# Moving the odd low pieces of the first normalisation from Pool to VectorE for half 0, and widening the first scale's column sums to a full PSUM bank

A Trainium2 kernel in raw Bass, reviewed for correctness before it was run.

## The reference

~~~python
import math
import jax, jax.numpy as jnp
from jax import lax
import numpy as np
D_MODEL = 1024
BATCH = 1
SEQ = 1024
DEPTH = 1
GLA_HEADS = 4
GLA_DK = 64
GLA_DV = 128
GLA_RANK = 16
GLA_TAU = 16.0
GLA_CHUNK = 16
DIFF_HEADS = 4
DIFF_DH = 64
DIFF_DV = 2 * DIFF_DH
Q_BLOCK = 128
ALIBI_MAX_BIAS = 8.0
D_FF = 2816
EPS = 1e-6
N_BRANCH = 2
N_MOD = 9
GLA_KW = GLA_HEADS * GLA_DK
GLA_VW = GLA_HEADS * GLA_DV
DIFF_QW = DIFF_HEADS * 2 * DIFF_DH
DIFF_VW = DIFF_HEADS * DIFF_DV
IN_SIZES = (GLA_KW, GLA_KW, GLA_VW, GLA_VW, GLA_RANK, DIFF_QW, DIFF_QW, DIFF_VW, N_BRANCH * D_MODEL)
IN_COLS = GLA_KW * 2 + GLA_VW * 2 + GLA_RANK + DIFF_QW * 2 + DIFF_VW + N_BRANCH * D_MODEL
kernel_name = "hybrid_gla_diffattn_macaron_adaln"
def split_points(sizes):
    pts, acc = [], 0
    for s in sizes[:-1]:
        acc += s
        pts.append(acc)
    return pts
def rmsnorm(x, g):
    xf = x.astype(jnp.float32)
    y = xf * lax.rsqrt(jnp.mean(xf * xf, axis=-1, keepdims=True) + EPS)
    return (y * g.astype(jnp.float32)).astype(x.dtype)
def modulate(xn, shift, scale):
    return xn * (1.0 + scale[:, None, :]) + shift[:, None, :]
def swiglu(x, w_in, w_out):
    g, u = jnp.split(x @ w_in, 2, axis=-1)
    return (jax.nn.silu(g) * u) @ w_out
def gla(q, k, v, a_low, w2, b2):
    B, S, _ = q.shape
    C = GLA_CHUNK
    N = S // C
    f32 = jnp.float32
    log_a = jax.nn.log_sigmoid((a_low @ w2 + b2).astype(f32)) / GLA_TAU
    def chunks(t, d):
        return t.reshape(B, N, C, GLA_HEADS, d).transpose(0, 3, 1, 2, 4).astype(f32)
    qc = chunks(q, GLA_DK) * (GLA_DK ** -0.5)
    kc = chunks(k, GLA_DK)
    vc = chunks(v, GLA_DV)
    b = jnp.cumsum(chunks(log_a, GLA_DK), axis=3)
    b_last = b[:, :, :, -1:, :]
    causal = jnp.tril(jnp.ones((C, C), dtype=bool))
    diff = b[:, :, :, :, None, :] - b[:, :, :, None, :, :]
    decay = jnp.exp(jnp.where(causal[:, :, None], diff, -jnp.inf))
    scores = jnp.einsum('bhntk,bhnsk,bhntsk->bhnts', qc, kc, decay)
    o_intra = jnp.einsum('bhnts,bhnsv->bhntv', scores, vc)
    kv = jnp.einsum('bhnck,bhncv->nbhkv', kc * jnp.exp(b_last - b), vc)
    chunk_decay = jnp.exp(b_last[:, :, :, 0, :]).transpose(2, 0, 1, 3)
    def step(state, inp):
        dec, kvn = inp
        return dec[..., None] * state + kvn, state
    s0 = jnp.zeros((B, GLA_HEADS, GLA_DK, GLA_DV), f32)
    _, s_prev = lax.scan(step, s0, (chunk_decay, kv))
    o_inter = jnp.einsum('bhnck,nbhkv->bhncv', qc * jnp.exp(b), s_prev)
    o = o_intra + o_inter
    return o.transpose(0, 2, 3, 1, 4).reshape(B, S, GLA_HEADS, GLA_DV).astype(v.dtype)
def diff_attention(q, k, v, lq1, lk1, lq2, lk2, lam_init):
    B, S, _ = q.shape
    H = DIFF_HEADS
    f32 = jnp.float32
    q = q.reshape(B, S, H, 2, DIFF_DH).transpose(0, 2, 3, 1, 4) * (DIFF_DH ** -0.5)
    k = k.reshape(B, S, H, 2, DIFF_DH).transpose(0, 2, 3, 1, 4)
    v = v.reshape(B, S, H, DIFF_DV).transpose(0, 2, 1, 3)
    lam = (jnp.exp(jnp.sum(lq1.astype(f32) * lk1.astype(f32)))
           - jnp.exp(jnp.sum(lq2.astype(f32) * lk2.astype(f32))) + lam_init)
    slopes = jnp.exp2(-ALIBI_MAX_BIAS * jnp.arange(1, H + 1, dtype=f32) / H)
    NB = S // Q_BLOCK
    qb = q.reshape(B, H, 2, NB, Q_BLOCK, DIFF_DH).transpose(3, 0, 1, 2, 4, 5)
    kpos = jnp.arange(S)
    def block(args):
        qi, i = args
        qpos = i * Q_BLOCK + jnp.arange(Q_BLOCK)
        rel = (qpos[:, None] - kpos[None, :]).astype(f32)
        s = jnp.einsum('bhiqd,bhikd->bhiqk', qi, k).astype(f32)
        s = s - slopes[None, :, None, None, None] * rel
        s = jnp.where(rel >= 0, s, -jnp.inf)
        p = jax.nn.softmax(s, axis=-1)
        a = p[:, :, 0] - lam * p[:, :, 1]
        return jnp.einsum('bhqk,bhkv->bhqv', a.astype(v.dtype), v)
    o = lax.map(block, (qb, jnp.arange(NB)))
    return o.transpose(1, 0, 3, 2, 4).reshape(B, S, H, DIFF_DV)
def token_mixer(u, w_in, gla_alpha_w2, gla_alpha_b, gla_head_norm,
                diff_lq1, diff_lk1, diff_lq2, diff_lk2, diff_head_norm,
                w_branch_a, w_branch_b, w_out, lam_init):
    B, S, _ = u.shape
    proj = u @ w_in
    gq, gk, gv, gr, ga, dq, dk, dv, gates = jnp.split(proj, split_points(IN_SIZES), axis=-1)
    ya = gla(gq, gk, gv, ga, gla_alpha_w2, gla_alpha_b)
    ya = rmsnorm(ya, gla_head_norm) * jax.nn.silu(gr).reshape(B, S, GLA_HEADS, GLA_DV)
    ya = ya.reshape(B, S, GLA_VW) @ w_branch_a
    yb = diff_attention(dq, dk, dv, diff_lq1, diff_lk1, diff_lq2, diff_lk2, lam_init)
    yb = rmsnorm(yb, diff_head_norm) * (1.0 - lam_init)
    yb = yb.reshape(B, S, DIFF_VW) @ w_branch_b
    g_a, g_b = jnp.split(jax.nn.sigmoid(gates), N_BRANCH, axis=-1)
    return (g_a * ya + g_b * yb) @ w_out
def setup_inputs(seed: int = 0) -> dict:
    key = jax.random.key(seed)
    ks = jax.random.split(key, 24)
    L, D = DEPTH, D_MODEL
    nrm = jax.random.normal
    def gain(k, n):
        return 1.0 + 0.02 * nrm(k, (L, n), jnp.float32)
    return {
        "x": nrm(ks[0], (BATCH, SEQ, D), jnp.float32),
        "c": nrm(ks[1], (BATCH, D), jnp.float32),
        "w_ada": nrm(ks[2], (L, D, N_MOD * D), jnp.float32) * (0.5 * D ** -0.5),
        "b_ada": 0.02 * nrm(ks[3], (L, N_MOD * D), jnp.float32),
        "ffn1_norm": gain(ks[4], D),
        "ffn1_w_in": nrm(ks[5], (L, D, 2 * D_FF), jnp.float32) * D ** -0.5,
        "ffn1_w_out": nrm(ks[6], (L, D_FF, D), jnp.float32) * D_FF ** -0.5,
        "mix_norm": gain(ks[7], D),
        "w_in": nrm(ks[8], (L, D, IN_COLS), jnp.float32) * D ** -0.5,
        "gla_alpha_w2": nrm(ks[9], (L, GLA_RANK, GLA_KW), jnp.float32) * GLA_RANK ** -0.5,
        "gla_alpha_b": 0.1 * nrm(ks[10], (L, GLA_KW), jnp.float32),
        "gla_head_norm": gain(ks[11], GLA_DV),
        "diff_lq1": 0.1 * nrm(ks[12], (L, DIFF_DH), jnp.float32),
        "diff_lk1": 0.1 * nrm(ks[13], (L, DIFF_DH), jnp.float32),
        "diff_lq2": 0.1 * nrm(ks[14], (L, DIFF_DH), jnp.float32),
        "diff_lk2": 0.1 * nrm(ks[15], (L, DIFF_DH), jnp.float32),
        "diff_head_norm": gain(ks[16], DIFF_DV),
        "w_branch_a": nrm(ks[17], (L, GLA_VW, D), jnp.float32) * GLA_VW ** -0.5,
        "w_branch_b": nrm(ks[18], (L, DIFF_VW, D), jnp.float32) * DIFF_VW ** -0.5,
        "w_out": nrm(ks[19], (L, D, D), jnp.float32) * D ** -0.5,
        "ffn2_norm": gain(ks[20], D),
        "ffn2_w_in": nrm(ks[21], (L, D, 2 * D_FF), jnp.float32) * D ** -0.5,
        "ffn2_w_out": nrm(ks[22], (L, D_FF, D), jnp.float32) * D_FF ** -0.5,
        "final_norm": 1.0 + 0.02 * nrm(ks[23], (D,), jnp.float32),
    }
def reference(x, c, w_ada, b_ada, ffn1_norm, ffn1_w_in, ffn1_w_out, mix_norm, w_in,
              gla_alpha_w2, gla_alpha_b, gla_head_norm, diff_lq1, diff_lk1, diff_lq2,
              diff_lk2, diff_head_norm, w_branch_a, w_branch_b, w_out, ffn2_norm,
              ffn2_w_in, ffn2_w_out, final_norm):
    h = x
    c_act = jax.nn.silu(c)
    for l in range(DEPTH):
        lam_init = 0.8 - 0.6 * math.exp(-0.3 * l)
        mod = c_act @ w_ada[l] + b_ada[l]
        (sh1, sc1, gt1, sh2, sc2, gt2, sh3, sc3, gt3) = jnp.split(mod, N_MOD, axis=-1)
        u = modulate(rmsnorm(h, ffn1_norm[l]), sh1, sc1)
        h = h + 0.5 * gt1[:, None, :] * swiglu(u, ffn1_w_in[l], ffn1_w_out[l])
        u = modulate(rmsnorm(h, mix_norm[l]), sh2, sc2)
        m = token_mixer(u, w_in[l], gla_alpha_w2[l], gla_alpha_b[l], gla_head_norm[l],
                        diff_lq1[l], diff_lk1[l], diff_lq2[l], diff_lk2[l], diff_head_norm[l],
                        w_branch_a[l], w_branch_b[l], w_out[l], lam_init)
        h = h + gt2[:, None, :] * m
        u = modulate(rmsnorm(h, ffn2_norm[l]), sh3, sc3)
        h = h + 0.5 * gt3[:, None, :] * swiglu(u, ffn2_w_in[l], ffn2_w_out[l])
    return rmsnorm(h, final_norm)
_drawn_inputs = setup_inputs
def setup_inputs(seed=0):
    import zlib
    import numpy as np
    out = dict(_drawn_inputs(seed))
    spreads = {}
    factors = {'b_ada': 2.951,
     'ffn1_norm': 8.0,
     'mix_norm': 8.0,
     'gla_alpha_b': 8.0,
     'gla_head_norm': 23.342,
     'diff_lq1': 7.387,
     'diff_lk1': 3.125,
     'diff_lq2': 64.0,
     'diff_lk2': 6.233,
     'diff_head_norm': 64.0,
     'ffn2_norm': 30.442,
     'final_norm': 8.42}
    for name, (base, spread) in spreads.items():
        noise = np.random.default_rng([zlib.crc32(name.encode()), seed]).standard_normal(out[name].shape)
        drawn = base * np.exp(spread * noise) if base else spread * noise
        out[name] = __import__('jax').numpy.asarray(drawn.astype(out[name].dtype))
    for name, factor in factors.items():
        out[name] = (out[name] * factor).astype(out[name].dtype)
    return out
~~~

## The kernel before

This version passed the check below.

Parts that the change does not touch are left out, as marked.

~~~python
import numpy as np
import concourse.bass as bass
from concourse import mybir
from contextlib import ExitStack
import itertools
F32 = mybir.dt.float32
F32R = mybir.dt.float32r
I32 = mybir.dt.int32
ALU = mybir.AluOpType
ACT = mybir.ActivationFunctionType
AX = mybir.AxisListType
P = 128
D = 1024
S = 1024
KT = D // P
TT = S // P
HALF = S // 2
D_FF = 2816
FT = D_FF // P
PAIRS = FT // 2
CLASSIC = 2
LAST = FT - 1
EPS = 1e-6
N_MOD = 9
SLOTS = 3
HS_SLOTS = 2 * SLOTS
TILE_HS = 7 * (FT - CLASSIC)
DOWN_STEPS = 7 * PAIRS
FFN_HS = 8 + TILE_HS + DOWN_STEPS
GLA_H, GLA_DK, GLA_DV, GLA_RANK, GLA_TAU = 4, 64, 128, 16, 16.0
DIFF_H, DIFF_DH, DIFF_DV, ALIBI = 4, 64, 128, 8.0
LAM_INIT = 0.2
KW, VW = GLA_H * GLA_DK, GLA_H * GLA_DV
QW, DVW = DIFF_H * 2 * DIFF_DH, DIFF_H * DIFF_DV
C_GQ, C_GK, C_GV, C_GR = 0, KW, 2 * KW, 2 * KW + VW
C_GA = C_GR + VW
C_DQ = C_GA + GLA_RANK
C_DK, C_DV = C_DQ + QW, C_DQ + 2 * QW
C_GATE = C_DV + DVW
CT = KW // P
LEVELS = 7
EC = (LEVELS + 2) * P
U_GA, U_GQ, U_GK, U_GV = 0, 1, 3, 5
U_HEAD, U_BRANCH = 9, 25
U_OUT = U_BRANCH + 12
MIX_UNITS = U_OUT + KT
EARLY = 3
_order = [("gate", 0, m) for m in range(EARLY)] + [("w", 0, 0), ("gate", 0, 3), ("w", 0, 1)]
_order += [("w", _br, _i) for _br in range(2) for _i in range(0 if _br else 2, 4)]
BRANCH_UNIT = {what: U_BRANCH + n for n, what in enumerate(_order)}
MB = 0
GATES = [(0, m) for m in range(EARLY + 1, KT)] + [(1, m) for m in range(KT)]
GATE_TILES = len(GATES) // 2
VALUE_TILE = GATE_TILES
TILES = GATE_TILES + 1
LAST_RING = 7 * TILES - 3
GATE_STEPS = 5
MIX_LOADS = (MIX_UNITS + len(GATES)) // SLOTS
STEPS = 7
# ... lines 60 to 64 left out
Q_PART = 6
READS = 4 * 7
ROWS = {}
# ... lines 68 to 72 left out
N_ROWS = _n
def build_program(nc, a, out):
    ctx = ExitStack()
    with ctx:
        def sb(name, shape, dt=F32):
            return ctx.enter_context(nc.sbuf_tensor(name, shape, dt))
        def sem(name):
            return ctx.enter_context(nc.semaphore(name))
# ... lines 81 to 99 left out
        with ExitStack() as st_:
            y_parts = st_.enter_context(nc.sbuf_tensor("y_parts", [P, 4, S], F32R))
# ... lines 102 to 107 left out
        def at(st_, name, shape, dt=F32):
            return st_.enter_context(nc.sbuf_tensor(name, shape, dt))
        FRONT = 18 * 1024
# ... lines 111 to 188 left out
        def half_(hf):
            return slice(hf * HALF, (hf + 1) * HALF)
        def un_place(n, hf, k):
            return (unm if n == 1 else unf)[:, hf + 2 * (k // 4), k % 4, :]
        def block_of(hf, kappa):
# ... lines 194 to 196 left out
            return both[:, 0], both[:, 1]
        def u_place(n, hf, k):
            if n == 1:
                return u_hi[:, hf, k, :], u_lo[:, hf, k, :]
# ... lines 201 to 251 left out
        G_ROW, O_ROW = h[:, 5, :], h[:, 6, :]
        staged = [u_lo[:, j // 4, 2 * (j % 4):2 * (j % 4) + 2, :].rearrange("p a b -> p (a b)").bitcast(F32) for j in range(8)]
        staged += [staged[j] for j in (0, 1, 7, 3)]
        gate_dram = nc.dram_tensor("gate_dram", (len(GATES), P, S), F32).ap()
        h_dram = nc.dram_tensor("h_dram", (P, KT * S), F32).ap()
        hid_dram = nc.dram_tensor("hid_dram", (7, PAIRS, P, HALF), F32).ap()
        ps = [ctx.enter_context(nc.psum_tensor(f"ps{i}", [P, HALF], F32)) for i in range(8)]
# ... lines 259 to 302 left out
        wa_high = sem("wa_high")
        w_high = sem("w_high")
        w_split = sem("w_split")
        unit_done = sem("unit_done")
        ga_done = sem("ga_done")
        sq_ready = sem("sq_ready")
        sq_used = sem("sq_used")
        ln_ready = sem("ln_ready")
        rstd_ready = sem("rstd_ready")
        un_ready = sem("un_ready")
        uhi_ready = sem("uhi_ready")
        un2_ready = sem("un2_ready")
        ulo_dve = sem("ulo_dve")
        ulo_pool = sem("ulo_pool")
        ms_done = sem("ms_done")
        out_half = sem("out_half")
        silu_ready = sem("silu_ready")
        prod_ready = sem("prod_ready")
        hid_out = sem("hid_out")
        x_high = sem("x_high")
        x_ready = sem("x_ready")
        sum_pool = sem("sum_pool")
        sum_dve = sem("sum_dve")
        acc_done = sem("acc_done")
        y_ready = sem("y_ready")
        low_init = sem("low_init")
# ... lines 329 to 413 left out
        W_IN = [a["ffn1_w_in"][0], a["ffn2_w_in"][0]]
        W_OUT = [a["ffn1_w_out"][0], a["ffn2_w_out"][0]]
# ... lines 416 to 439 left out
        FILL = [("r", 0), ("r", 1), ("q", 0), ("k", 0), ("v", 0), ("v", 1), ("q", 1), ("k", 1)]
        FILL_UNIT = {"r": 0, "q": 1, "k": 2, "v": 3}
# ... lines 442 to 455 left out
        FIRST = [("k", 0), ("k", 1), ("q", 0), ("q", 1)]
# ... lines 457 to 463 left out
        X_BANK = (0, 1, 4, 5)
        GAIN_BANK = (5, 6, 7, 4)
        VALUE_BANK = {2: 0, 3: 2}
        TURN_BANK = (6, 6, 0, 2)
        Z_BANK = (4, 5, 6, 7)
        DEFERRED = 4 * TT - 4
# ... lines 470 to 479 left out
        LATE = KT - SLOTS
        by_product = [(hf, 4 * kg + j) for hf, kg in ((1, 0), (0, 1), (0, 0), (1, 1)) for j in range(4)]
        SQUARES = [by_half, by_product, [(hf, k) for k in range(LATE) for hf in range(2)] +
                   [(hf, k) for hf in range(2) for k in range(LATE, KT)], by_product]
        SQUARE_AT = [30, 33, 36, 39, 58, 60, 62, 64, 69, 69, 70, 70]
        ADD_AT = [34, 37, 40, 61, 63, 65, 70, 70, 71, 71]
        MS_AT, ROOT_AT = 71, 74
        SUM_LAG = 4
# ... lines 488 to 499 left out
        def half_added(n, hf):
            return max(add_count(n, *x) for x in added(n) if x[0] == hf)
        def piece(n, hf, k):
            return (2 * n + hf) * KT + k
        def out_res(m, hf):
# ... lines 505 to 517 left out
        POOL_LEVELS = 6
        def k_products(eng, t, c, levels):
            for l in levels:
                e = first_halves(ed[c][:, l * P:(l + 1) * P], l)
                mult = eng.tensor_tensor(e, e, first_halves(gk[c][:, tile(t)], l), ALU.mult)
            return mult
        def ada_loaded(m, k):
            if (m, k) == (1, 3):
                return quarter_rest[0], 16
            if (m, k) == (1, KT - 1):
                return quarter_rest[1], 16
            return ada_in[m * KT // 2 + k // 2], 16 if (m, k) in ((1, 2), (1, KT - 2)) else 32
        def sum_cols(m):
            if m == 1:
                return ps[6][:, KT:2 * KT]
            return ps[7 if m in (0, 3, 5, 7) else 3][:, 0:KT]
        def acc_of(m):
            if isinstance(m, int) and m < 2:
                return ada_acc01[m]
            return ada_acc
        def tile_hs(f, t):
            return f * FFN_HS + 8 + 7 * (t - CLASSIC)
        def down_hs(f, n):
            return f * FFN_HS + 8 + TILE_HS + n
        def step(f, t, what):
            pair_steps = 2 * STEPS + 4
            return pair_steps * (f * (PAIRS - 1) + t // 2 - 1) + (STEPS + 1) * (t % 2) + what
# ... lines 545 to 576 left out
        def weight_sum(engine, f, n, odd):
# ... lines 578 to 584 left out
            if which == Q_S3:
                engine.wait_ge(*quarter_loaded(f, "Q10", k))
                engine.tensor_tensor(q0, q0, q2, ALU.subtract).then_inc(done, 1)
            elif which == Q_S2:
                engine.wait_ge(*quarter_loaded(f, "Q11", k))
                engine.wait_ge(done, sum_count(f, Q_S3, k))
                engine.tensor_tensor(s2_place(k), q3, q0, ALU.subtract).then_inc(done, 1)
            elif which == Q_S1:
                engine.tensor_tensor(q2, q2, q3, ALU.add).then_inc(done, 1)
            else:
                engine.wait_ge(done, sum_count(f, Q_S2, k))
                engine.tensor_tensor(q1, q1, s2_place(k), ALU.subtract).then_inc(done, 1)
        def quarter_loaded(f, name, k):
            if name in ("Q01", "Q11") and k >= Q_PART:
# ... lines 599 to 667 left out
        T_DVE = [(what, i) for what in ("T2", "T1", "T3", "T4") for i in range(3)]
        T_POOL = [(what, 3) for what in ("T2", "T1", "T3", "T4")]
# ... lines 670 to 692 left out
        def _(sp):
# ... lines 694 to 725 left out
            def hidden_in(f, n):
                if n >= 4:
                    sp.wait_ge(x_ready, f * DOWN_STEPS + n - 3)
                sp.dma_start(x_raw[:, n % 4, :], hid_dram[n // PAIRS, n % PAIRS]).then_inc(x_in[n % 4], 16)
            def quarter_load(f, done, out_, half_m, odd, k0, k1):
                rows = W_OUT[f].rearrange("(k two p) c -> two p k c", two=2, p=P)
                sp.dma_start(out_, rows[odd][:, k0:k1, half_m * HALF:(half_m + 1) * HALF]).then_inc(done, 16)
            def down(f):
                n = tile_hs(f, LAST)
# ... lines 735 to 812 left out
            W = a["w_in"][0]
# ... lines 814 to 906 left out
        def _(pool):
            nc.gpsimd.memset(ident[:], 0.0).then_inc(const_ready, 1)
            nc.gpsimd.memset(ones[:], 1.0).then_inc(const_ready, 1)
            nc.gpsimd.memset(eps_c[:], EPS).then_inc(const_ready, 1)
            pool.wait_ge(const_ready, 3)
            nc.gpsimd.affine_select(out=ident[:], in_=ident[:], compare_op=ALU.not_equal, fill=1.0, base=0,
                                    pattern=[[-1, P]], channel_multiplier=1).then_inc(const_ready, 1)
            def select(out_, in_, pattern, base, step, op):
                nc.gpsimd.affine_select(out=out_, in_=in_, compare_op=op, fill=0.0, base=base, pattern=pattern,
                                        channel_multiplier=step).then_inc(const_ready, 1)
# ... lines 917 to 967 left out
            def low_hs(n, src):
                hi, lo = hs_place(n)
                pool.wait_ge(wa_high, wa_count(n))
                nc.gpsimd.tensor_tensor(lo, src, hi.bitcast(F32), ALU.subtract).then_inc(hs_ready, 1)
            def adds(n, first=0, last=2 * KT):
                for hf, k in SQUARES[n][first:last]:
                    if k == 0:
                        continue
                    pool.wait_ge(sq_ready, sq_count(n, hf, k))
                    c = add_count(n, hf, k)
                    if k >= 2:
                        pool.wait_ge(sq_used, c - 1)
                    nc.gpsimd.tensor_tensor(rstd[n][hf], rstd[n][hf], sq_b[n][c % 2], ALU.add).then_inc(sq_used, 1)
            def lows(n, hf, ks):
                for k in ks:
                    j = piece(n, hf, k)
                    hi, lo = u_place(n, hf, k)
                    pool.wait_ge(un2_ready, j // 2 + 1)
                    if n == 0:
                        pool.wait_ge(uhi_ready, j + 1)
                    nc.gpsimd.tensor_tensor(lo, un_place(n, hf, k), hi.bitcast(F32), ALU.subtract).then_inc(ulo_pool, 1)
            def norm(n):
                if n == 0:
                    first_low(0, 0)
                    first_low(1, 0)
                    first_low(0, 1)
                    lows(n, 0, (1,))
                    first_low(1, 1)
                    lows(n, 0, (3, 5, 7))
                elif n == 1:
                    pool.wait_ge(w_high, U_GA + 1)
                    nc.gpsimd.tensor_tensor(narrow(ga_w, 1), narrow(w_raw), narrow(ga_w).bitcast(F32),
                                            ALU.subtract).then_inc(w_split, 1)
                    lows(n, 0, (1,))
                    unit_low(1)
                    lows(n, 0, (3, 5))
                    split_unit(U_GQ + 1)
                    lows(n, 0, (7,))
                    pool.wait_ge(mod_ready, N_MOD - 1)
                    pool.wait_ge(x_ready, DOWN_STEPS)
                    nc.gpsimd.memset(low, 1.0).then_inc(low_init, 1)
                else:
                    adds(n, 0, 14)
                    classic_low(1, 0)
                    lows(n, 0, (1,))
                    classic_low(1, 1)
                    lows(n, 0, (3, 5, 7))
                    classic_low(1, 2)
                lows(n, 1, (1, 3, 5, 7))
                if n == 0:
                    classic_low(0, 2)
            def t_low(q, what, i):
                hi, lo = t_place(q, what, i)
                pool.wait_ge(thi_ready, thi_index(q, what, i))
                nc.gpsimd.tensor_tensor(lo, t_raw_place(q, what, i), hi.bitcast(F32), ALU.subtract).then_inc(tlo_pool, 1)
            def token_sums(q):
                pool.wait_ge(uhi_ready, piece(q, 1, KT - 1) + 1)
                pool.wait_ge(un2_ready, piece(q, 1, KT - 1) // 2 + 1)
                if q == 2:
                    classic_low(1, 3)
# ... lines 1028 to 1077 left out
            def gate_low_hs(n, src):
                hi, lo = gate_place(n)
                pool.wait_ge(gate_high, GATE_HIGH + n + 1)
                nc.gpsimd.tensor_tensor(lo, src, hi.bitcast(F32), ALU.subtract).then_inc(gate_low, 1)
            def gate_tile(t):
                g0, g1, u0, u1 = gate_halves(t)
# ... lines 1084 to 1148 left out
        def _(act):
# ... lines 1150 to 1154 left out
            def squares(n, first, last):
                for hf, k in SQUARES[n][first:last]:
                    h_final(n, hf, k)
                    out_ = rstd[n][hf]
                    if (hf, k) in added(n):
# ... lines 1160 to 1162 left out
                        out_ = sq_b[n][c % 2]
                    nc.scalar.activation(out_, h[:, k, half(hf)], ACT.Square).then_inc(sq_ready, 1)
            def root(n, hf):
                act.wait_ge(ms_done, 2 * n + hf - 1)
# ... lines 1167 to 1186 left out
            def norm(n, first=0, last=2 * KT):
                for hf, k in by_half[first:last]:
# ... lines 1189 to 1210 left out
                    un = un_place(n, hf, k)
                    nc.scalar.activation(u_place(n, hf, k)[0], un, ACT.Identity, bias=sh).then_inc(uhi_ready, 1)
                    if k % 2:
                        act.wait_ge(uhi_ready, j + 1)
                        nc.scalar.activation(un, un, ACT.Identity, bias=sh).then_inc(un2_ready, 1)
            def t_high(q, what, i):
                done = t_pool if i == 3 else t_dve
                act.wait_ge(done, t_index(q, "T4" if what == "T2" else what, i))
                if what == "T3":
                    t_lowered(act, q, "T1", i)
# ... lines 1221 to 1335 left out
            def ffn(f):
# ... lines 1337 to 1339 left out
                down(f)
            def copy(out_, in_, done, scale=1.0):
                nc.scalar.activation(out_, in_, ACT.Copy, scale=scale).then_inc(done, 1)
            def gate_hs(n):
                t, p = divmod(n, 7)
# ... lines 1345 to 1402 left out
            def mixer():
# ... lines 1404 to 1418 left out
                for b in range(4):
                    act.wait_ge(ez_ready, b + 1)
                    nc.scalar.activation(la_b[b], la_b[b], ACT.Ln, bias=ones[:, 0:1]).then_inc(lz_ready, 1)
                for b in range(4):
                    act.wait_ge(la_ready, b + 1)
# ... lines 1424 to 1634 left out
            def first_norm():
                act.wait_ge(scale_ready, 1)
                act.wait_ge(mod_ready, 1)
                for hf, k in by_half:
# ... lines 1639 to 1651 left out
                    else:
                        act.wait_ge(un_ready, j + 2)
                    nc.scalar.activation(u_place(0, hf, k)[0], un, ACT.Copy).then_inc(uhi_ready, 1)
            act.wait_ge(const_ready, 4)
            for t in range(TT):
                x_square(t)
                x_copy(2 * t)
                if t == 2:
                    act.wait_ge(vecT_ready, 1)
                    nc.scalar.activation(c_act[:], fm("c"), ACT.Silu).then_inc(c_ready, 1)
                    nc.scalar.preload_act_table_set("natural_log_exp_and_others")
                if t >= 4:
# ... lines 1664 to 1666 left out
            act.wait_ge(lam_ps, 1)
            nc.scalar.activation(lams[:, 2:4], ps[6][:, 0:2], ACT.Exp).then_inc(lam_e, 1)
            for i in range(2 * TT, DEFERRED):
                x_copy(i)
# ... lines 1671 to 1699 left out
        def _(dve):
            def chunk(m):
                acc = acc_of(m)
                for k in range(KT if m == 0 else KT - 1):
                    piece_ = ada_full[:, KT * m + k, :]
                    dve.wait_ge(*ada_loaded(m, k))
                    if k == 0:
                        nc.vector.tensor_scalar(acc, piece_, c_act[:, 0:1], None, ALU.mult).then_inc(ada_used, 1)
                    else:
                        dve.wait_ge(ada_used, KT * m + k)
                        nc.vector.scalar_tensor_tensor(acc, piece_, c_act[:, k:k + 1], acc,
                                                       ALU.mult, ALU.add).then_inc(ada_used, 1)
            def ada_piece(m, q):
# ... lines 1713 to 1716 left out
                if q < 2:
                    if not (isinstance(m, int) and m == 2):
                        dve.wait_ge(ada_sum, m)
                    nc.vector.tensor_scalar(acc, ada_half[:, c, :], c_act[:, 0:1], None,
                                            ALU.mult).then_inc(half_used, 1)
                else:
                    dve.wait_ge(half_used, i - 1)
                    nc.vector.scalar_tensor_tensor(acc, ada_half[:, c, :], c_act[:, k:k + 1],
                                                   acc, ALU.mult, ALU.add).then_inc(half_used, 1)
            def chunk_out(m):
                dve.wait_ge(ada_sum, m + 1)
                nc.vector.tensor_tensor(mod[:, bass.ds(m * KT, KT)], sum_cols(m), vecT[:, bass.ds(m * KT, KT)],
                                        ALU.add).then_inc(mod_ready, 2 if m == 0 else 1)
            def scale(n, g):
# ... lines 1731 to 1742 left out
            def un_of(n, i):
                hf, k = by_half[i]
                j = piece(n, hf, k)
                if k == 0:
                    dve.wait_ge(rstd_ready, 2 * n + hf + 1)
                nc.vector.scalar_tensor_tensor(un_place(n, hf, k), root_place(n, hf), scale_c[:, n, k:k + 1],
                                               h[:, k, half(hf)], ALU.mult, ALU.mult).then_inc(un_ready, 1)
            def low_of(n, i):
                hf, k = by_half[i]
                dve.wait_ge(uhi_ready, piece(n, hf, k) + 1)
                hi, lo = u_place(n, hf, k)
                nc.vector.scalar_tensor_tensor(lo, un_place(n, hf, k), mod[:, 3 * n * KT + k:3 * n * KT + k + 1],
                                               hi.bitcast(F32), ALU.add, ALU.subtract).then_inc(ulo_dve, 1)
            def norm(n, first=0):
                dve.wait_ge(scale_ready, n + 1)
                for i in range(first, 2 * KT + 1):
                    if n == 2 and i in (3, 6):
                        out_residual(KT - 2 if i == 3 else KT - 1, 1)
                    if n == 2 and i in (5, 7):
                        adds(2, 12 + i // 7, 13 + i // 7)
                    if i < 2 * KT:
                        un_of(n, i)
                    if i % 2:
                        low_of(n, i - 1)
            def first_norm():
                dve.wait_ge(scale_ready, 1)
                dve.wait_ge(h_act, 20)
                for i in range(0, 2 * KT + 2, 2):
                    if i == KT:
                        dve.wait_ge(h_act, 4 * TT - 4)
                    if i < 2 * KT:
                        hf, k = by_half[i]
                        un = un_place(0, hf, k)
                        nc.vector.tensor_scalar(un, un, scale_c[:, 0, k:k + 1], mod[:, k:k + 1], ALU.mult,
                                                ALU.add).then_inc(un_ready, 2)
                    if i > 0:
                        hf, k = by_half[i - 2]
                        hi, lo = u_place(0, hf, k)
                        dve.wait_ge(uhi_ready, piece(0, hf, k) + 1)
                        nc.vector.tensor_tensor(lo, un_place(0, hf, k), hi.bitcast(F32),
                                                ALU.subtract).then_inc(ulo_dve, 1)
            def second_norm():
                low_of(1, 0)
                un_of(1, 4)
                low_of(1, 2)
                un_of(1, 5)
                un_of(1, 6)
                low_of(1, 4)
                reads(0, 6)
                adds(1, 10, 12)
                un_of(1, 7)
                low_of(1, 6)
                adds(1, 12, 14)
# ... lines 1796 to 1803 left out
            def final_gain(k):
                return vecT[:, ROWS["final_norm"][0] + k:ROWS["final_norm"][0] + k + 1]
            def final_y(k):
                nc.vector.scalar_tensor_tensor(h[:, k, half(0)], h[:, k, half(0)], final_gain(k), rstd[3][0],
                                               ALU.mult, ALU.mult).then_inc(y_ready, 1)
            def t_low(q, what, i):
                hi, lo = t_place(q, what, i)
                dve.wait_ge(thi_ready, thi_index(q, what, i))
                nc.vector.tensor_tensor(lo, t_raw_place(q, what, i), hi.bitcast(F32), ALU.subtract).then_inc(tlo_dve, 1)
            def token_sums(q):
                sh = 3 * q * KT + 4
                nc.vector.tensor_tensor(dsh[:, q // 2, :], mod[:, sh:sh + 4], mod[:, sh - 4:sh], ALU.subtract).then_inc(dsh_ready, 1)
                dve.wait_ge(dsh_ready, q + 1)
                dve.wait_ge(uhi_ready, piece(q, 1, KT - 1) + 1)
                dve.wait_ge(un_ready, piece(q, 1, KT - 1) + 1)
                for i in range(3):
                    u00, u01, u10, u11 = [(unm if q == 1 else unf)[:, j, i] for j in range(4)]
                    shift = mod[:, sh + i:sh + i + 1]
                    if i == 1 or q == 0:
                        if i == 1:
                            dve.wait_ge(un2_ready, piece(q, 1, 5) // 2 + 1)
                            dve.wait_ge(ulo_pool, piece(q, 1, 5) // 2 + 1)
                        nc.vector.tensor_tensor(u00, u01, u00, ALU.subtract).then_inc(t_dve, 1)
                        nc.vector.tensor_tensor(u01, u11, u01, ALU.subtract).then_inc(t_dve, 1)
                        dve.wait_ge(t_dve, t_index(q, "T1", i))
                        nc.vector.tensor_tensor(u11, u11, u00, ALU.subtract).then_inc(t_dve, 1)
                        dve.wait_ge(t_dve, t_index(q, "T2", i))
                        nc.vector.tensor_tensor(t_raw_place(q, "T4", i), u10, u11, ALU.subtract).then_inc(t_dve, 1)
                        continue
                    nc.vector.tensor_tensor(u00, u01, u00, ALU.subtract).then_inc(t_dve, 1)
                    nc.vector.scalar_tensor_tensor(u01, u11, dsh[:, q // 2, i:i + 1], u01, ALU.add,
                                                   ALU.subtract).then_inc(t_dve, 1)
                    dve.wait_ge(t_dve, t_index(q, "T1", i))
                    nc.vector.scalar_tensor_tensor(u11, u11, shift, u00, ALU.add, ALU.subtract).then_inc(t_dve, 1)
# ... lines 1838 to 1844 left out
            def classic_prod(f, t, hf):
# ... lines 1846 to 1851 left out
                nc.vector.tensor_tensor(prod_place(t, hf), g, ps[4 - 4 * t + 2 + hf][:], ALU.mult).then_inc(prod_ready, 1)
            def hidden_sums(t, done, count, f=None):
                b00, b10, t2, t1, t3, b11, t4_ = [hid_raw[:, j, :] for j in range(7)]
                dve.wait_ge(done, count)
                if t % 2 == 0:
                    nc.vector.tensor_tensor(t1, t3, b00, ALU.subtract).then_inc(done, 1)
                else:
                    nc.vector.tensor_tensor(t2, b11, t1, ALU.subtract).then_inc(done, 1)
                    nc.vector.tensor_tensor(t3, b11, t3, ALU.subtract).then_inc(done, 1)
                    if f is not None:
                        x_low(f, 3)
                    dve.wait_ge(done, count + 1)
                    nc.vector.tensor_tensor(t4_, b10, t2, ALU.subtract).then_inc(done, 1)
            def classic(f):
                classic_prod(f, 0, 0)
# ... lines 1867 to 1967 left out
            def ffn(f):
# ... lines 1969 to 1977 left out
                down(f)
            def low_part(out_, x, hi, done):
                nc.vector.tensor_tensor(out_, x, hi.bitcast(F32), ALU.subtract).then_inc(done, 1)
            def low_scaled(out_, x, scale, hi, done):
                nc.vector.scalar_tensor_tensor(out_, x, scale, hi.bitcast(F32), ALU.mult, ALU.subtract).then_inc(done, 1)
            def gate_tile(t):
                b = gate_banks(t)
# ... lines 1985 to 2279 left out
            dve.wait_ge(vec_t, 1)
            nc.vector.tensor_copy(vecT[:, 0:N_ROWS], ps[7][:, 0:N_ROWS]).then_inc(vecT_ready, 1)
            dve.wait_ge(vecT_ready, 1)
            nc.vector.tensor_copy(gains[:, 0:1], fm("gla_head_norm")).then_inc(gains_ready, 1)
# ... lines 2284 to 2295 left out
            chunk(0)
            dve.wait_ge(lam_e, 1)
            nc.vector.tensor_tensor(lams[:, 4:5], lams[:, 3:4], lams[:, 2:3], ALU.subtract).then_inc(lam_ready, 1)
            dve.wait_ge(lam_ready, 1)
# ... lines 2300 to 2323 left out
        def _(pe):
            def three(out_, w, x, start, stop):
                for q, (i, j) in enumerate(((0, 0), (0, 1), (1, 0))):
                    mm = nc.tensor.matmul(out_, w[i], x[j], start=(start and q == 0), stop=(stop and q == 2))
                return mm
            def mean_square(n, hf):
                pe.wait_ge(sq_used, half_added(n, hf))
                nc.tensor.matmul(ms_bank(n, hf)[:], ones[:], rstd[n][hf], start=True, stop=True).then_inc(ms_done, 1)
            def second_query(hf, k):
                u = U_GQ + 1
                return three(ps[6 + hf][:], (w_hi[:, u, tile(k)], w_lo[:, u, tile(k)]),
                             (u_hi[:, hf, k, :], u_lo[:, hf, k, :]), k == 0, k == KT - 1)
            def first_units():
                for hf, k in by_half:
                    j = piece(1, hf, k)
                    pe.wait_ge(ulo_pool if k % 2 else ulo_dve, j // 2 + 1)
                    pe.wait_ge(w_split, U_GA + 1)
                    for q, u in enumerate((u_hi, u_lo)):
                        mm = nc.tensor.matmul(ps[hf][0:2 * GLA_RANK, :], ga_w[:, k, :],
                                              u[:, hf, k, :], start=(k == 0 and q == 0), stop=(k == KT - 1 and q == 1))
                    if k == KT - 1:
                        mm.then_inc(ga_done, 1)
                    pe.wait_ge(w_split, U_GQ + 1)
                    mm = three(ps[2 + hf][:], (w_hi[:, U_GQ, tile(k)], w_lo[:, U_GQ, tile(k)]),
                               (u_hi[:, hf, k, :], u_lo[:, hf, k, :]), k == 0, k == KT - 1)
                    if (hf, k) == (1, KT - 1):
                        mm.then_inc(unit_done, 2)
                    if (hf, k) == (0, 6):
# ... lines 2352 to 2355 left out
                        for k_ in range(KT):
                            second_query(0, k_)
                    if hf == 1:
                        mm = second_query(1, k)
                mm.then_inc(unit_done, 1)
            def column_sums(m):
                if isinstance(m, int) and m < 2:
                    pe.wait_ge(ada_used, KT + (KT - 1) * m)
                else:
                    pe.wait_ge(half_used, 2 * KT * (m - 1))
                acc = acc_of(m)
                for j in range(KT):
                    mm = nc.tensor.matmul(sum_cols(m)[:, j:j + 1], acc[:, tile(j)], ones[:, 0:1], start=(m != 1),
                                          stop=True, skip_group_check=True)
                mm.then_inc(ada_sum, 1)
            def first_scale():
                pe.wait_ge(c_ready, 1)
                pe.wait_ge(vecT_ready, 1)
                nc.tensor.matmul(sum_cols(1), ident[:], vecT[:, KT:2 * KT], start=True, stop=False, skip_group_check=True)
                pe.wait_ge(*ada_loaded(1, KT - 1))
                for j in range(KT):
                    nc.tensor.matmul(sum_cols(1)[:, j:j + 1], ada_full[:, 2 * KT - 1, tile(j)], c_act[:, KT - 1:KT],
                                     start=False, stop=False, skip_group_check=True)
                column_sums(1)
            def project(n, slot, bank, first=None, made=None, after=None):
                pe.wait_ge(w_split, n + 1)
                for k in range(KT):
                    if first is not None:
                        pe.wait_ge(made, first + 2 * k + 2)
                    c = slice(k * P, (k + 1) * P)
                    for w, u in ((w_hi, u_hi), (w_hi, u_lo), (w_lo, u_hi)):
                        for hf in range(2):
                            mm = nc.tensor.matmul(ps[bank + hf][:], w[:, slot, c], u[:, hf, k, :],
                                                  start=(k == 0 and u is u_hi and w is w_hi),
# ... lines 2390 to 2394 left out
            def classic(f, t):
                n = 2 * f
                if (f, t) == (0, 1):
                    pe.wait_ge(h_act, 4 * TT - 4)
                for hf in ((0, 1), (1, 0))[t]:
                    order = [(k, i) for i in range(2) for k in range(KT)]
                    if (t, hf) == (0, 0) or (f, t) == (1, 0):
                        order = [(k, i) for k in range(KT) for i in range(2)]
                    for k, i in order:
                        unit = 2 * t + i
                        pe.wait_ge(hs_ready, (2 if k < 4 else 4) if (f, t) == (0, 0) else f * FFN_HS + 2 * unit + 2)
                        if t == 0:
                            j = piece(n, hf, k)
                            pe.wait_ge(ulo_pool if k % 2 else ulo_dve, j // 2 + 1)
                        hi, lo = block_of(hf, k // 4)
                        mm = three(ps[4 - 4 * t + 2 * i + hf][:],
                                   (w_hi[:, unit % SLOTS, tile(k)], w_lo[:, unit % SLOTS, tile(k)]),
                                   (hi[:, k % 4, :], lo[:, k % 4, :]), k == 0, k == KT - 1)
                        if k == KT - 1:
                            if hf == (1, 0)[t]:
                                mm.then_inc(hs_used, 2)
                            else:
                                mm.then_inc(classic_done, 1)
                        if (t, hf, i, k) == (0, 0, 0, 4) and n == 2:
                            mean_square(n, 1)
            def product(n, block, bank, first):
                pe.wait_ge(hs_ready, n + 1)
                ring = ring_of(n)
                hi, lo = block
                for k in range(4):
                    c = slice(ring % 2 * HALF + k * P, ring % 2 * HALF + (k + 1) * P)
                    w = (w_hi[:, ring // 2, c], w_lo[:, ring // 2, c])
                    for q, (i, x) in enumerate(((0, hi), (0, lo), (1, hi))):
                        mm = nc.tensor.matmul(ps[bank][:], w[i], x[:, k, :], start=(first and k == 0 and q == 0),
                                              stop=(k == 3 and q == 2), skip_group_check=True)
                mm.then_inc(hs_used, 1)
            def gate_product(n, block, bank, first):
                pe.wait_ge(gate_low, GATE_LOW + n + 1)
                w_h, w_l = gate_place(n)
                hi, lo = block
                for k in range(4):
                    for q, (w, x) in enumerate(((w_h, hi), (w_h, lo), (w_l, hi))):
                        mm = nc.tensor.matmul(bank[:], w[:, tile(k)], x[:, k, :], start=(first and k == 0 and q == 0),
                                              stop=(k == 3 and q == 2), skip_group_check=True)
                mm.then_inc(gate_used, 1)
            def gate_tile(t):
# ... lines 2441 to 2570 left out
            def mixer():
# ... lines 2572 to 2642 left out
                def scores(t, c):
# ... lines 2644 to 2664 left out
                    if t < TT - 1:
                        n = piece_at["T", t, c]
                        free_piece(n)
                        nc.tensor.transpose(ps[4 + n % 2][:, 0:P], ed[c][:, (LEVELS + 1) * P:EC],
                                            ident[:]).then_inc(piece_ready, 1)
                def first_part(t, j, steps=(0, 1)):
                    n, part = t // 2, 2 * (t % 2) + j
# ... lines 2672 to 2683 left out
                def sum_squares(t):
                    n = piece_at["ms", t]
                    free_piece(n)
                    pe.wait_ge(ogsq_ready, t + 1)
                    nc.tensor.matmul(ps[4 + n % 2][:], ones[:], og_sq, start=True, stop=True).then_inc(piece_ready, 1)
                pe.wait_ge(gv_act, 2)
                pe.wait_ge(gv_dve, 2)
# ... lines 2691 to 2898 left out
            for i in range(4 * TT):
                t, kg = x_group(i)
                if i == 5:
                    pe.wait_ge(vec_in, 16 * len(ROWS))
                    nc.tensor.transpose(ps[7][:, 0:N_ROWS], vec[0:N_ROWS, :], ident[0:N_ROWS, 0:N_ROWS]).then_inc(vec_t, 1)
                if i == 2 * TT:
                    pe.wait_ge(lam_s, 2)
                    nc.tensor.matmul(ps[6][:, 0:2], ones[0:1, :], lams[0:1, 0:2], start=True, stop=True).then_inc(lam_ps, 1)
                if i < 2 * TT and kg == 0:
                    pe.wait_ge(x_in[t // 2], 32)
# ... lines 2909 to 2946 left out
NAMES = ["x", "c", "w_ada", "b_ada", "ffn1_norm", "ffn1_w_in", "ffn1_w_out", "mix_norm", "w_in",
# ... lines 2948 to 2950 left out
def kernel(**inputs):
# ... lines 2952 to 2955 left out
    for name in NAMES:
        arr = np.ascontiguousarray(inputs[name])
        arrays[f"in_{name}"] = arr
        args[name] = nc.dram_tensor(f"in_{name}", arr.shape, mybir.dt.from_np(arr.dtype), kind="ExternalInput").ap()
    out = nc.dram_tensor("out_h", (1, S, D), F32, kind="ExternalOutput").ap()
# ... lines 2961 to 2964 left out
~~~

## The change

The first FFN's input norm should deliver its half-0 low parts sooner, so VectorE now makes the odd pieces of half 0 next to the even ones, while Pool keeps the odd pieces of half 1. The two completion semaphores are renamed after the parity they count, `ulo_even` and `ulo_odd`, and keep their totals. The column sums of the first scale are computed 64 columns wide per feature tile, filling bank `ps[6]`. The result is read through a strided view, and a wait on `lam_e` protects the lambda values that share the bank.

~~~diff
--- before.py
+++ after.py
@@ -311,10 +311,10 @@
         rstd_ready = sem("rstd_ready")
         un_ready = sem("un_ready")
         uhi_ready = sem("uhi_ready")
         un2_ready = sem("un2_ready")
-        ulo_dve = sem("ulo_dve")
-        ulo_pool = sem("ulo_pool")
+        ulo_even = sem("ulo_even")
+        ulo_odd = sem("ulo_odd")
         ms_done = sem("ms_done")
         out_half = sem("out_half")
         silu_ready = sem("silu_ready")
         prod_ready = sem("prod_ready")
@@ -526,11 +526,12 @@
                 return quarter_rest[0], 16
             if (m, k) == (1, KT - 1):
                 return quarter_rest[1], 16
             return ada_in[m * KT // 2 + k // 2], 16 if (m, k) in ((1, 2), (1, KT - 2)) else 32
+        WIDE = HALF // KT
         def sum_cols(m):
             if m == 1:
-                return ps[6][:, KT:2 * KT]
+                return ps[6][:].rearrange("p (j w) -> p j w", w=WIDE)[:, :, 0]
             return ps[7 if m in (0, 3, 5, 7) else 3][:, 0:KT]
         def acc_of(m):
             if isinstance(m, int) and m < 2:
                 return ada_acc01[m]
@@ -984,17 +985,15 @@
                     hi, lo = u_place(n, hf, k)
                     pool.wait_ge(un2_ready, j // 2 + 1)
                     if n == 0:
                         pool.wait_ge(uhi_ready, j + 1)
-                    nc.gpsimd.tensor_tensor(lo, un_place(n, hf, k), hi.bitcast(F32), ALU.subtract).then_inc(ulo_pool, 1)
+                    nc.gpsimd.tensor_tensor(lo, un_place(n, hf, k), hi.bitcast(F32), ALU.subtract).then_inc(ulo_odd, 1)
             def norm(n):
                 if n == 0:
                     first_low(0, 0)
                     first_low(1, 0)
                     first_low(0, 1)
-                    lows(n, 0, (1,))
                     first_low(1, 1)
-                    lows(n, 0, (3, 5, 7))
                 elif n == 1:
                     pool.wait_ge(w_high, U_GA + 1)
                     nc.gpsimd.tensor_tensor(narrow(ga_w, 1), narrow(w_raw), narrow(ga_w).bitcast(F32),
                                             ALU.subtract).then_inc(w_split, 1)
@@ -1751,9 +1750,9 @@
                 hf, k = by_half[i]
                 dve.wait_ge(uhi_ready, piece(n, hf, k) + 1)
                 hi, lo = u_place(n, hf, k)
                 nc.vector.scalar_tensor_tensor(lo, un_place(n, hf, k), mod[:, 3 * n * KT + k:3 * n * KT + k + 1],
-                                               hi.bitcast(F32), ALU.add, ALU.subtract).then_inc(ulo_dve, 1)
+                                               hi.bitcast(F32), ALU.add, ALU.subtract).then_inc(ulo_even, 1)
             def norm(n, first=0):
                 dve.wait_ge(scale_ready, n + 1)
                 for i in range(first, 2 * KT + 1):
                     if n == 2 and i in (3, 6):
@@ -1763,8 +1762,12 @@
                     if i < 2 * KT:
                         un_of(n, i)
                     if i % 2:
                         low_of(n, i - 1)
+            def first_piece_low(hf, k, done):
+                hi, lo = u_place(0, hf, k)
+                dve.wait_ge(uhi_ready, piece(0, hf, k) + 1)
+                nc.vector.tensor_tensor(lo, un_place(0, hf, k), hi.bitcast(F32), ALU.subtract).then_inc(done, 1)
             def first_norm():
                 dve.wait_ge(scale_ready, 1)
                 dve.wait_ge(h_act, 20)
                 for i in range(0, 2 * KT + 2, 2):
@@ -1776,12 +1779,11 @@
                         nc.vector.tensor_scalar(un, un, scale_c[:, 0, k:k + 1], mod[:, k:k + 1], ALU.mult,
                                                 ALU.add).then_inc(un_ready, 2)
                     if i > 0:
                         hf, k = by_half[i - 2]
-                        hi, lo = u_place(0, hf, k)
-                        dve.wait_ge(uhi_ready, piece(0, hf, k) + 1)
-                        nc.vector.tensor_tensor(lo, un_place(0, hf, k), hi.bitcast(F32),
-                                                ALU.subtract).then_inc(ulo_dve, 1)
+                        first_piece_low(hf, k, ulo_even)
+                        if hf == 0:
+                            first_piece_low(hf, k + 1, ulo_odd)
             def second_norm():
                 low_of(1, 0)
                 un_of(1, 4)
                 low_of(1, 2)
@@ -1821,9 +1823,9 @@
                     shift = mod[:, sh + i:sh + i + 1]
                     if i == 1 or q == 0:
                         if i == 1:
                             dve.wait_ge(un2_ready, piece(q, 1, 5) // 2 + 1)
-                            dve.wait_ge(ulo_pool, piece(q, 1, 5) // 2 + 1)
+                            dve.wait_ge(ulo_odd, piece(q, 1, 5) // 2 + 1)
                         nc.vector.tensor_tensor(u00, u01, u00, ALU.subtract).then_inc(t_dve, 1)
                         nc.vector.tensor_tensor(u01, u11, u01, ALU.subtract).then_inc(t_dve, 1)
                         dve.wait_ge(t_dve, t_index(q, "T1", i))
                         nc.vector.tensor_tensor(u11, u11, u00, ALU.subtract).then_inc(t_dve, 1)
@@ -2335,9 +2337,9 @@
                              (u_hi[:, hf, k, :], u_lo[:, hf, k, :]), k == 0, k == KT - 1)
             def first_units():
                 for hf, k in by_half:
                     j = piece(1, hf, k)
-                    pe.wait_ge(ulo_pool if k % 2 else ulo_dve, j // 2 + 1)
+                    pe.wait_ge(ulo_odd if k % 2 else ulo_even, j // 2 + 1)
                     pe.wait_ge(w_split, U_GA + 1)
                     for q, u in enumerate((u_hi, u_lo)):
                         mm = nc.tensor.matmul(ps[hf][0:2 * GLA_RANK, :], ga_w[:, k, :],
                                               u[:, hf, k, :], start=(k == 0 and q == 0), stop=(k == KT - 1 and q == 1))
@@ -2364,18 +2366,22 @@
                 else:
                     pe.wait_ge(half_used, 2 * KT * (m - 1))
                 acc = acc_of(m)
                 for j in range(KT):
-                    mm = nc.tensor.matmul(sum_cols(m)[:, j:j + 1], acc[:, tile(j)], ones[:, 0:1], start=(m != 1),
-                                          stop=True, skip_group_check=True)
+                    out_, x = ((ps[6][:, j * WIDE:(j + 1) * WIDE], ones[:, 0:WIDE]) if isinstance(m, int) and m == 1 else
+                               (sum_cols(m)[:, j:j + 1], ones[:, 0:1]))
+                    mm = nc.tensor.matmul(out_, acc[:, tile(j)], x, start=(m != 1), stop=True, skip_group_check=True)
                 mm.then_inc(ada_sum, 1)
             def first_scale():
                 pe.wait_ge(c_ready, 1)
                 pe.wait_ge(vecT_ready, 1)
-                nc.tensor.matmul(sum_cols(1), ident[:], vecT[:, KT:2 * KT], start=True, stop=False, skip_group_check=True)
+                pe.wait_ge(lam_e, 1)
+                nc.tensor.matmul(ps[6][:], ident[:], vecT[:, KT:2 * KT].unsqueeze(2).to_broadcast([P, KT, WIDE]),
+                                 start=True, stop=False, skip_group_check=True)
                 pe.wait_ge(*ada_loaded(1, KT - 1))
                 for j in range(KT):
-                    nc.tensor.matmul(sum_cols(1)[:, j:j + 1], ada_full[:, 2 * KT - 1, tile(j)], c_act[:, KT - 1:KT],
+                    nc.tensor.matmul(ps[6][:, j * WIDE:(j + 1) * WIDE], ada_full[:, 2 * KT - 1, tile(j)],
+                                     c_act[:, KT - 1:KT].to_broadcast([P, WIDE]),
                                      start=False, stop=False, skip_group_check=True)
                 column_sums(1)
             def project(n, slot, bank, first=None, made=None, after=None):
                 pe.wait_ge(w_split, n + 1)
@@ -2404,9 +2410,9 @@
                         unit = 2 * t + i
                         pe.wait_ge(hs_ready, (2 if k < 4 else 4) if (f, t) == (0, 0) else f * FFN_HS + 2 * unit + 2)
                         if t == 0:
                             j = piece(n, hf, k)
-                            pe.wait_ge(ulo_pool if k % 2 else ulo_dve, j // 2 + 1)
+                            pe.wait_ge(ulo_odd if k % 2 else ulo_even, j // 2 + 1)
                         hi, lo = block_of(hf, k // 4)
                         mm = three(ps[4 - 4 * t + 2 * i + hf][:],
                                    (w_hi[:, unit % SLOTS, tile(k)], w_lo[:, unit % SLOTS, tile(k)]),
                                    (hi[:, k % 4, :], lo[:, k % 4, :]), k == 0, k == KT - 1)
~~~

## The check

The check is the build for the chip, then a run in the instruction-level simulator with its race detector on. The run must end, and the outputs must be finite and agree with the reference within bounds. The ways it can end:

A. it passes
B. a data race: two accesses to the same memory (SBUF, PSUM or DRAM) that nothing orders, a PSUM bank conflict among them
C. a semaphore race: a wait that different increments can meet, or an increment or clear that is not ordered with a wait and can change what the wait sees
D. deadlock or hang: instructions wait on each other for ever, whether the build finds the cycle, the simulator stops, or the run times out
E. NaN or inf turns up in an output or on the way
F. wrong values: finite, but they differ from the reference by more than the check allows
G. a read of memory that was never written or still holds another tile's data, or an access out of bounds
H. the build refuses the kernel: no space, an operand or instruction that the hardware rules do not allow, or a check of the builder such as low-precision accumulation
I. the chip stops the program with an error

## The review, before the run

**`ulo_odd` (least trusted).** Before the change, Pool alone incremented this counter. Now two engines do so in norm 0. VectorE adds four through `first_piece_low(hf, k + 1, ulo_odd)` for half 0, and Pool adds four through `lows(n, 1, (1, 3, 5, 7))`. PE waits for `j // 2 + 1`, so pieces (0,1), (0,3), (0,5), (0,7) wait for 1 to 4 and half 1 waits for 5 to 8. The totals match, and `piece(1, 0, 1)` still waits for 9. What remains is whether Pool's first increment must follow VectorE's fourth.

- VectorE at i = 8 issues un(1,0), taking `un_ready` to 10. Only then does it issue low(0,6) and low(0,7). The last of these is the fourth `ulo_odd` increment.
- ScalarE's piece (1,0) waits `un_ready, j + 2` = 10, which un(1,0) meets. It then goes on to (1,1) and raises `uhi_ready` to 10.
- Pool's low(1,1) waits for `un2_ready` >= 5 and `uhi_ready` >= 10. Neither needs low(0,7).

The order therefore allows three VectorE increments plus one Pool increment to meet PE's wait for 4. PE's previous wait, `ulo_even` >= 4, covers low(0,6), which VectorE issues before low(0,7), so it does not help. PE could then read the low part of (0,7) before it is written.

No hidden wait on either renamed semaphore can close this, since the diff shows every use and none is in ScalarE. Pool's second increment is ordered: it needs `uhi_ready` 12, hence un(1,2), which follows low(0,7). One pair is therefore unordered.

Likely timing hides it. VectorE needs two 512-column operations, while the other path needs about three ScalarE operations and a Pool operation. A detector that judges order rather than times should still object. The code elsewhere often keeps one counter per engine (`t_dve`/`t_pool`, `tlo_dve`/`tlo_pool`, `sum_dve`/`sum_pool`) or, as in the visible Pool `adds`, waits on the preceding `sq_used` count.

**Data of the moved lows.** VectorE reads `un` and `hi` after `uhi_ready` >= piece + 1. ScalarE makes `hi` from the finished odd `un`, so this should also cover the write counted by `un2_ready`. That branch is partly out of view.

**Deadlock in `first_norm`.** At i = 2, low(0,1) needs `uhi_ready` 2, which needs only un(0,0) and ScalarE's own odd piece. Each later step likewise needs only un pieces already issued. No cycle appears.

**Later users of `ulo_odd`.** `token_sums(0)` waits for 7 on VectorE, whose own four are earlier in its stream, so three of Pool's are required. Norms 1 and 2 use Pool alone. Both are safe.

**Bank `ps[6]`.** The wide write now covers columns 0:2, which the lambda Exp reads. `pe.wait_ge(lam_e, 1)` orders the write after that read. ScalarE reaches that Exp after `lam_ps`, which PE raises at i = 2*TT. VectorE passes a `lam_e` wait after `chunk(0)`, and `column_sums(1)` needs chunk 1 in `ada_used`, so for the matmuls of `column_sums(1)` the dependency probably existed already. The next writer, `classic(0, 0)`, waits for low pieces that exist only after the scale was consumed.

**Shapes and accumulation.** WIDE = 512 / 8 = 64, and eight blocks of 64 fill the 2 KiB bank, within the limit of one bank per matmul stated in the Trainium skill's "PSUM — Partial Sum Buffer". One `start=True` matmul covers all 512 columns and the later ones add. The strided view takes column 64j, which holds bias plus both partial sums, so the values are unchanged. `ones[:, 0:WIDE]` fits the 128 columns. The remaining build risk is the zero-step moving operand of shape [P, 8, 64] against a flat 512-column output. The element counts agree.

**Numerics.** The same subtraction on fp32 data moves between engines, with no new rounding of consequence.

Chances: A 19%, B 7%, C 62%, D 4%, E 1%, F 2%, G 1%, H 4%, I 0%.

Forecast: C

## The result

The version failed with a semaphore race.

~~~text
SemaphoreRace: Pool (I-1291) increments semaphore 160:ulo_odd from 4 to 5 and is not ordered after PE (I-11411)'s wait for it >= 4, which can be met by DVE (I-7136) (incremented it to 4) and also by this update: on hardware the wait may pass after either.
~~~

## The repair

A later version passed the same check. Against the failing version:

~~~diff
--- before.py
+++ after.py
@@ -1006,18 +1006,20 @@
                     pool.wait_ge(x_ready, DOWN_STEPS)
                     nc.gpsimd.memset(low, 1.0).then_inc(low_init, 1)
                 else:
                     adds(n, 0, 14)
                     classic_low(1, 0)
                     lows(n, 0, (1,))
                     classic_low(1, 1)
                     lows(n, 0, (3, 5, 7))
                     classic_low(1, 2)
+                if n == 0:
+                    pool.wait_ge(ulo_odd, KT // 2)
                 lows(n, 1, (1, 3, 5, 7))
                 if n == 0:
                     classic_low(0, 2)
             def t_low(q, what, i):
                 hi, lo = t_place(q, what, i)
                 pool.wait_ge(thi_ready, thi_index(q, what, i))
                 nc.gpsimd.tensor_tensor(lo, t_raw_place(q, what, i), hi.bitcast(F32), ALU.subtract).then_inc(tlo_pool, 1)
             def token_sums(q):
                 pool.wait_ge(uhi_ready, piece(q, 1, KT - 1) + 1)
~~~

## Why

The fault is that `ulo_odd` gets its first eight increments from two engines, and one pair of these increments has no order.

VectorE adds four through `first_piece_low(hf, k + 1, ulo_odd)`, guarded by `if hf == 0:`. Pool adds four through `lows(n, 1, (1, 3, 5, 7))`. PE waits in `classic` with `pe.wait_ge(ulo_odd if k % 2 else ulo_even, j // 2 + 1)`. For piece (0,7), j = 7, so PE waits for 4. The intended fourth increment is VectorE's for that same piece.

The earliest moment for Pool's first increment can be counted, taking `by_half` as half 0 and then half 1.

- VectorE's `first_norm` makes the low parts of (0,1), (0,3) and (0,5) at i = 2, 4 and 6. The counter stands at 3.
- At i = 8 VectorE first issues the scale of (1,0), which takes `un_ready` to 10. Only after it come the low parts of (0,6) and (0,7).
- ScalarE's visible `act.wait_ge(un_ready, j + 2)` asks for 10 at j = 8. ScalarE can then finish (1,0) and (1,1).
- Pool's low part of (1,1) asks for `uhi_ready` 10 and `un2_ready` 5. Neither depends on VectorE's low part of (0,7).

So 3 + 1 from Pool can also make 4. The tool says this: the wait for 4 "can be met by DVE (I-7136) (incremented it to 4) and also by this update". In the run Pool's increment went "from 4 to 5", so VectorE came first there. The objection is to the missing order.

No wait for another value of the counter is ambiguous in this way. Pool cannot increment before VectorE's third, so the waits for 1 to 3 are safe. Pool's second increment needs `uhi_ready` 12. That needs the scale of (1,2) at i = 10, which stands after the low part of (0,7) in VectorE's stream. A value of 5 therefore always includes all four of VectorE's increments.

Before the change Pool made all eight odd pieces, so its own program order kept the counts in order. Moving half of the work without splitting the counter removed that order.

The repair adds `pool.wait_ge(ulo_odd, KT // 2)` under `if n == 0:`, in front of `lows(n, 1, (1, 3, 5, 7))`. KT // 2 is 4. Until Pool passes this wait, only VectorE has incremented the counter, so 4 means all four half-0 pieces are written. PE's wait for 4 can then be met only by VectorE's fourth increment. This is a cure, because it adds a real order between the two producers.

The repair adds no cycle: VectorE's four half-0 lows need nothing from Pool's half-1 lows, and the repaired version passed.

Everything else in the change is kept in the repaired version. The renaming, the 64-column sums in `ps[6]`, the strided `sum_cols(1)` and the wait on `lam_e` have nothing to do with the message.

Two things remain open. At k = 7 the loop over i issues the wait for 4 twice, and the message does not say which of the two is I-11411. The lines of ScalarE's `first_norm` that handle odd pieces are left out; the message shows that they hold no ordering wait, but not their exact form.

## On a chip

Yes, if the timing falls that way: PE could pass its wait for 4 on Pool's increment while VectorE's low part of (0,7) is still unwritten, and the matmul would take old bytes through its operand `lo` and could give wrong sums without an error. This rests on the code and on the Trainium skill's "Trainium Architecture — The Big Picture", by which engines run in parallel and are ordered only by semaphores. In the simulated run VectorE came first, and no chip run is shown.

## The review in hindsight

The review forecast the right letter and named the pair that the tool reported. The deciding step was to place the scale of (1,0) before the low part of (0,7) inside trip i = 8. From that it found that Pool's chain asks for `un_ready` 10 and `uhi_ready` 10 but nothing later, so "three VectorE increments plus one Pool increment" could meet the wait for 4. It also showed why only Pool's first increment is loose.

There is one small gap. The review says "No hidden wait on either renamed semaphore can close this". That is sound for `ulo_even` and `ulo_odd`, since every use must appear in the diff.

It does not cover a wait on another semaphore in the hidden odd branch of ScalarE's `first_norm`. A wait for `un_ready` 12 there would have ordered the pair. The forecast assumed that no such wait exists, and the message confirmed it.

## What to carry to other kernels

When part of a producer's work moves to another engine and both engines raise the same semaphore, that semaphore loses the program order that gave its counts a meaning, even if the totals still match. For each wait value, work out every mix of increments from all engines that can reach it, using what each increment itself waits for. If a later piece can stand in for an earlier one, the wait needs a cure, such as a counter each for the producers, or an order of the later increment after the earlier one or after the wait that it could meet: the repair made the second producer wait for the first one's full count before its first increment, and such a wait must be checked for a cycle.
